# Feed-forward up-projection reworked: operand tiles in fixed rings, units run one at a time instead of in pairs, and the first unit pair's prologue adapted to both

A Trainium2 kernel in Tile, reviewed for correctness before it was run.

## The reference

~~~python
import jax, jax.numpy as jnp
from jax import lax
import numpy as np
D_MODEL = 1024
BATCH = 1
SEQ = 1024
DEPTH = 2
N_A = DEPTH // 2
N_B = DEPTH - N_A
MEM_LEN = 256
MEM_HEADS = 4
MEM_DH = D_MODEL // (2 * MEM_HEADS)
MEM_WIDTH = MEM_HEADS * MEM_DH
GLA_HEADS = 4
GLA_DV = D_MODEL // (2 * GLA_HEADS)
GLA_DK = GLA_DV // 2
GLA_QK = GLA_HEADS * GLA_DK
GLA_V = GLA_HEADS * GLA_DV
GLA_RANK = 16
GLA_TAU = 16.0
GLA_CHUNK = 64
NSA_HEADS = 8
NSA_GROUPS = 2
NSA_HPG = NSA_HEADS // NSA_GROUPS
NSA_DH = D_MODEL // (2 * NSA_HEADS)
NSA_WIDTH = NSA_HEADS * NSA_DH
KV_WIDTH = NSA_GROUPS * NSA_DH
CMP_BLOCK = 32
CMP_STRIDE = 16
CMP_HIDDEN = 256
SEL_BLOCK = 64
SEL_TOPN = 16
WINDOW = 512
Q_BLOCK = 128
FFN_DIM = ((8 * D_MODEL // 3 + 127) // 128) * 128
CONV_WIDTH = 3
EPS = 1e-6
A_PROJ = 2 * GLA_QK + 2 * GLA_V + GLA_RANK + MEM_WIDTH
B_PROJ = NSA_WIDTH + 3 * NSA_HEADS + MEM_WIDTH
SHARED_KV_PROJ = 6 * KV_WIDTH
kernel_name = 'yoco_gla_nsa_hybrid'
F32 = jnp.float32
def rmsnorm(x, g):
    xf = x.astype(F32)
    y = xf * lax.rsqrt(jnp.mean(xf * xf, axis=-1, keepdims=True) + EPS)
    return y.astype(x.dtype) * g
def split_cols(z, widths):
    idx = [int(i) for i in np.cumsum(widths)[:-1]]
    return jnp.split(z, idx, axis=-1)
def masked_softmax(s, mask):
    s = jnp.where(mask, s.astype(F32), -jnp.inf)
    m = jnp.max(s, axis=-1, keepdims=True)
    m = jnp.where(jnp.isfinite(m), m, 0.0)
    e = jnp.exp(s - m)
    return e / jnp.maximum(jnp.sum(e, axis=-1, keepdims=True), 1e-30)
def alibi_slopes(n):
    return jnp.exp2(-8.0 * jnp.arange(1, n + 1, dtype=F32) / n)
def mem_attend(mq, mem_k, mem_v):
    B, T, _ = mq.shape
    qh = mq.reshape(B, T, MEM_HEADS, MEM_DH) * (MEM_DH ** -0.5)
    s = jnp.einsum('bthd,bmhd->bhtm', qh, mem_k)
    p = jax.nn.softmax(s.astype(F32), axis=-1).astype(mem_v.dtype)
    return jnp.einsum('bhtm,bmhd->bthd', p, mem_v).reshape(B, T, MEM_WIDTH)
def gla_chunked(q, k, v, log_a):
    B, T, H, DK = q.shape
    DV = v.shape[-1]
    C = GLA_CHUNK
    NC = T // C
    def chunks(a):
        return a.astype(F32).reshape(B, NC, C, H, a.shape[-1]).transpose(1, 0, 3, 2, 4)
    causal = jnp.tril(jnp.ones((C, C), dtype=bool))[:, :, None]
    def step(S, inp):
        qc, kc, vc, gc = inp
        b = jnp.cumsum(gc, axis=2)
        b_last = b[:, :, -1:, :]
        o_inter = jnp.einsum('bhtd,bhde->bhte', qc * jnp.exp(b), S)
        decay = jnp.exp(jnp.where(causal, b[:, :, :, None, :] - b[:, :, None, :, :], -jnp.inf))
        attn = jnp.einsum('bhtd,bhsd,bhtsd->bhts', qc, kc, decay)
        o = o_inter + jnp.einsum('bhts,bhse->bhte', attn, vc)
        S = jnp.exp(b_last[:, :, 0, :])[..., None] * S + jnp.einsum('bhsd,bhse->bhde', kc * jnp.exp(b_last - b), vc)
        return S, o
    S0 = jnp.zeros((B, H, DK, DV), F32)
    _, o = lax.scan(step, S0, (chunks(q), chunks(k), chunks(v), chunks(log_a)))
    return o.transpose(1, 0, 3, 2, 4).reshape(B, T, H, DV)
def gla_layer_mix(h, mem_k, mem_v, w_in, w_alpha, b_alpha, g_head, w_out):
    B, T, _ = h.shape
    q, k, v, r, alr, mq = split_cols(h @ w_in, [GLA_QK, GLA_QK, GLA_V, GLA_V, GLA_RANK, MEM_WIDTH])
    q = q.reshape(B, T, GLA_HEADS, GLA_DK) * (GLA_DK ** -0.5)
    k = k.reshape(B, T, GLA_HEADS, GLA_DK)
    v = v.reshape(B, T, GLA_HEADS, GLA_DV)
    log_a = jax.nn.log_sigmoid((alr @ w_alpha + b_alpha).astype(F32)) / GLA_TAU
    log_a = log_a.reshape(B, T, GLA_HEADS, GLA_DK)
    o = gla_chunked(q, k, v, log_a).astype(h.dtype)
    o = rmsnorm(o, g_head).reshape(B, T, GLA_V) * jax.nn.silu(r)
    m = mem_attend(mq, mem_k, mem_v)
    return jnp.concatenate([o, m], axis=-1) @ w_out
def compress_blocks(a, pe, w1, w2):
    B, T, G, DH = a.shape
    n_sub = CMP_BLOCK // CMP_STRIDE
    sub = a.reshape(B, T // CMP_STRIDE, CMP_STRIDE, G, DH)
    ncmp = T // CMP_STRIDE - n_sub + 1
    blocks = jnp.concatenate([sub[:, i:i + ncmp] for i in range(n_sub)], axis=2)
    blocks = blocks + pe[:, None, :]
    flat = blocks.transpose(0, 1, 3, 2, 4).reshape(B, ncmp, G, CMP_BLOCK * DH)
    return jax.nn.gelu(flat @ w1) @ w2
def nsa_shared_kv(x, g_kv, w_kv, pe_k, pe_v, w_ck1, w_ck2, w_cv1, w_cv2):
    B, T, _ = x.shape
    kv = (rmsnorm(x, g_kv) @ w_kv).reshape(B, T, 6, NSA_GROUPS, NSA_DH)
    k_c, v_c, k_s, v_s, k_w, v_w = [kv[:, :, i] for i in range(6)]
    return (compress_blocks(k_c, pe_k, w_ck1, w_ck2), compress_blocks(v_c, pe_v, w_cv1, w_cv2),
            k_s, v_s, k_w, v_w)
def selection_overlap(ncmp, ns):
    cs = jnp.arange(ncmp) * CMP_STRIDE
    ss = jnp.arange(ns) * SEL_BLOCK
    ov = jnp.minimum(cs[:, None] + CMP_BLOCK, ss[None, :] + SEL_BLOCK) - jnp.maximum(cs[:, None], ss[None, :])
    return jnp.clip(ov, 0, None).astype(F32) / CMP_BLOCK
def nsa_attend(q, gates, k_cmp, v_cmp, k_slc, v_slc, k_win, v_win):
    B, T, H, DH = q.shape
    G, HPG = NSA_GROUPS, NSA_HPG
    nqb = T // Q_BLOCK
    ncmp = k_cmp.shape[1]
    ns = T // SEL_BLOCK
    n_sel = min(SEL_TOPN, ns)
    slope = alibi_slopes(H).reshape(G, HPG)[None, None, :, :, None]
    cmp_end = jnp.arange(ncmp) * CMP_STRIDE + CMP_BLOCK - 1
    overlap = selection_overlap(ncmp, ns)
    def to_blocks(a):
        return a.reshape(B, ns, SEL_BLOCK, G, DH).transpose(0, 3, 1, 2, 4)
    ks_b, vs_b = to_blocks(k_slc), to_blocks(v_slc)
    pad = ((0, 0), (WINDOW, 0), (0, 0), (0, 0))
    kw_pad, vw_pad = jnp.pad(k_win, pad), jnp.pad(v_win, pad)
    gather = jax.vmap(jax.vmap(lambda blocks, ix: blocks[ix]))
    sel_off = jnp.arange(SEL_BLOCK)
    win_off = jnp.arange(Q_BLOCK + WINDOW)
    blk = jnp.arange(ns)
    def one_block(inp):
        qi, gi, bi = inp
        t = bi * Q_BLOCK + jnp.arange(Q_BLOCK)
        dist_c = (t[:, None] - cmp_end[None, :])
        s = jnp.einsum('bqghd,bngd->bqghn', qi, k_cmp).astype(F32) - slope * dist_c.astype(F32)[None, :, None, None, :]
        p_c = masked_softmax(s, (dist_c >= 0)[None, :, None, None, :])
        o_c = jnp.einsum('bqghn,bngd->bqghd', p_c.astype(v_cmp.dtype), v_cmp)
        cur = t // SEL_BLOCK
        imp = jnp.einsum('bqghn,nj->bqgj', p_c, overlap)
        valid = (blk[None, :] <= cur[:, None])[None, :, None, :]
        forced = ((blk[None, :] == 0) | (blk[None, :] == cur[:, None]) | (blk[None, :] == cur[:, None] - 1))[None, :, None, :]
        imp = jnp.where(forced, jnp.inf, jnp.where(valid, imp, -jnp.inf))
        _, idx = lax.top_k(imp, n_sel)
        idx = idx.transpose(0, 2, 1, 3)
        kg = gather(ks_b, idx).reshape(B, G, Q_BLOCK, n_sel * SEL_BLOCK, DH)
        vg = gather(vs_b, idx).reshape(B, G, Q_BLOCK, n_sel * SEL_BLOCK, DH)
        pos = (idx[..., None] * SEL_BLOCK + sel_off).reshape(B, G, Q_BLOCK, n_sel * SEL_BLOCK)
        dist_s = (t[None, None, :, None] - pos).transpose(0, 2, 1, 3)[:, :, :, None, :]
        s = jnp.einsum('bqghd,bgqsd->bqghs', qi, kg).astype(F32) - slope * dist_s.astype(F32)
        p_s = masked_softmax(s, dist_s >= 0)
        o_s = jnp.einsum('bqghs,bgqsd->bqghd', p_s.astype(vg.dtype), vg)
        start = bi * Q_BLOCK
        kw = lax.dynamic_slice_in_dim(kw_pad, start, Q_BLOCK + WINDOW, axis=1)
        vw = lax.dynamic_slice_in_dim(vw_pad, start, Q_BLOCK + WINDOW, axis=1)
        kpos = start - WINDOW + win_off
        dist_w = t[:, None] - kpos[None, :]
        mask_w = ((dist_w >= 0) & (dist_w < WINDOW) & (kpos >= 0)[None, :])[None, :, None, None, :]
        s = jnp.einsum('bqghd,bkgd->bqghk', qi, kw).astype(F32) - slope * dist_w.astype(F32)[None, :, None, None, :]
        p_w = masked_softmax(s, mask_w)
        o_w = jnp.einsum('bqghk,bkgd->bqghd', p_w.astype(vw.dtype), vw)
        return gi[..., 0:1] * o_c + gi[..., 1:2] * o_s + gi[..., 2:3] * o_w
    qb = q.reshape(B, nqb, Q_BLOCK, G, HPG, DH).transpose(1, 0, 2, 3, 4, 5)
    gb = gates.reshape(B, nqb, Q_BLOCK, G, HPG, 3).transpose(1, 0, 2, 3, 4, 5).astype(q.dtype)
    out = lax.map(one_block, (qb, gb, jnp.arange(nqb)))
    return out.transpose(1, 0, 2, 3, 4, 5).reshape(B, T, H * DH)
def nsa_layer_mix(h, shared, mem_k, mem_v, w_in, w_out):
    B, T, _ = h.shape
    q, gl, mq = split_cols(h @ w_in, [NSA_WIDTH, 3 * NSA_HEADS, MEM_WIDTH])
    q = q.reshape(B, T, NSA_HEADS, NSA_DH) * (NSA_DH ** -0.5)
    gates = jax.nn.sigmoid(gl.reshape(B, T, NSA_HEADS, 3))
    o = nsa_attend(q, gates, *shared)
    m = mem_attend(mq, mem_k, mem_v)
    return jnp.concatenate([o, m], axis=-1) @ w_out
def conv_ffn(h, w_up, conv_w, conv_b, w_down):
    T = h.shape[1]
    a, b = jnp.split(h @ w_up, 2, axis=-1)
    a_pad = jnp.pad(a, ((0, 0), (CONV_WIDTH - 1, 0), (0, 0)))
    a = sum(a_pad[:, j:j + T] * conv_w[j] for j in range(CONV_WIDTH)) + conv_b
    return (jax.nn.silu(a) * b) @ w_down
def setup_inputs(seed: int = 0) -> dict:
    key = jax.random.key(seed)
    ks = jax.random.split(key, 26)
    def nrm(k, shape, scale):
        return jax.random.normal(k, shape, F32) * scale
    def gain(k, shape):
        return 1.0 + 0.02 * jax.random.normal(k, shape, F32)
    D = D_MODEL
    return {
        'x': nrm(ks[0], (BATCH, SEQ, D), 1.0),
        'mem': nrm(ks[1], (BATCH, MEM_LEN, D), 1.0),
        'g_mix': gain(ks[2], (DEPTH, D)),
        'g_ffn': gain(ks[3], (DEPTH, D)),
        'g_mem': gain(ks[4], (DEPTH, D)),
        'w_mem_kv': nrm(ks[5], (DEPTH, D, 2 * MEM_WIDTH), D ** -0.5),
        'w_up': nrm(ks[6], (DEPTH, D, 2 * FFN_DIM), D ** -0.5),
        'conv_w': nrm(ks[7], (DEPTH, CONV_WIDTH, FFN_DIM), CONV_WIDTH ** -0.5),
        'conv_b': nrm(ks[8], (DEPTH, FFN_DIM), 0.01),
        'w_down': nrm(ks[9], (DEPTH, FFN_DIM, D), FFN_DIM ** -0.5),
        'a_w_in': nrm(ks[10], (N_A, D, A_PROJ), D ** -0.5),
        'a_w_alpha': nrm(ks[11], (N_A, GLA_RANK, GLA_QK), GLA_RANK ** -0.5),
        'a_b_alpha': nrm(ks[12], (N_A, GLA_QK), 0.01),
        'a_g_head': gain(ks[13], (N_A, GLA_DV)),
        'a_w_out': nrm(ks[14], (N_A, GLA_V + MEM_WIDTH, D), (GLA_V + MEM_WIDTH) ** -0.5),
        'g_kv': gain(ks[15], (D,)),
        'w_kv': nrm(ks[16], (D, SHARED_KV_PROJ), D ** -0.5),
        'pe_k': nrm(ks[17], (CMP_BLOCK, NSA_DH), 0.1),
        'pe_v': nrm(ks[18], (CMP_BLOCK, NSA_DH), 0.1),
        'w_ck1': nrm(ks[19], (CMP_BLOCK * NSA_DH, CMP_HIDDEN), (CMP_BLOCK * NSA_DH) ** -0.5),
        'w_ck2': nrm(ks[20], (CMP_HIDDEN, NSA_DH), CMP_HIDDEN ** -0.5),
        'w_cv1': nrm(ks[21], (CMP_BLOCK * NSA_DH, CMP_HIDDEN), (CMP_BLOCK * NSA_DH) ** -0.5),
        'w_cv2': nrm(ks[22], (CMP_HIDDEN, NSA_DH), CMP_HIDDEN ** -0.5),
        'b_w_in': nrm(ks[23], (N_B, D, B_PROJ), D ** -0.5),
        'b_w_out': nrm(ks[24], (N_B, NSA_WIDTH + MEM_WIDTH, D), (NSA_WIDTH + MEM_WIDTH) ** -0.5),
        'g_final': gain(ks[25], (D,)),
    }
def reference(x, mem, g_mix, g_ffn, g_mem, w_mem_kv, w_up, conv_w, conv_b, w_down,
              a_w_in, a_w_alpha, a_b_alpha, a_g_head, a_w_out,
              g_kv, w_kv, pe_k, pe_v, w_ck1, w_ck2, w_cv1, w_cv2,
              b_w_in, b_w_out, g_final):
    B, M, _ = mem.shape
    shared = None
    for l in range(DEPTH):
        if l == N_A:
            shared = nsa_shared_kv(x, g_kv, w_kv, pe_k, pe_v, w_ck1, w_ck2, w_cv1, w_cv2)
        mkv = (rmsnorm(mem, g_mem[l]) @ w_mem_kv[l]).reshape(B, M, 2, MEM_HEADS, MEM_DH)
        mem_k, mem_v = mkv[:, :, 0], mkv[:, :, 1]
        h = rmsnorm(x, g_mix[l])
        if l < N_A:
            x = x + gla_layer_mix(h, mem_k, mem_v, a_w_in[l], a_w_alpha[l], a_b_alpha[l], a_g_head[l], a_w_out[l])
        else:
            j = l - N_A
            x = x + nsa_layer_mix(h, shared, mem_k, mem_v, b_w_in[j], b_w_out[j])
        x = x + conv_ffn(rmsnorm(x, g_ffn[l]), w_up[l], conv_w[l], conv_b[l], w_down[l])
    return rmsnorm(x, g_final)
_drawn_inputs = setup_inputs
def setup_inputs(seed=0):
    import zlib
    import numpy as np
    out = dict(_drawn_inputs(seed))
    spreads = {}
    factors = {'g_mix': 2.741,
     'g_ffn': 2.956,
     'g_mem': 8.0,
     'conv_b': 8.0,
     'a_b_alpha': 8.0,
     'a_g_head': 5.801,
     'g_kv': 8.0,
     'pe_k': 8.0,
     'pe_v': 23.076,
     'g_final': 7.853}
    for name, (base, spread) in spreads.items():
        noise = np.random.default_rng([zlib.crc32(name.encode()), seed]).standard_normal(out[name].shape)
        drawn = base * np.exp(spread * noise) if base else spread * noise
        out[name] = __import__('jax').numpy.asarray(drawn.astype(out[name].dtype))
    for name, factor in factors.items():
        out[name] = (out[name] * factor).astype(out[name].dtype)
    return out
~~~

## The kernel before

This version passed the check below.

Parts that the change does not touch are left out, as marked.

~~~python
from contextlib import ExitStack
import concourse.bass as bass
import concourse.tile as tile
from concourse import mybir
from concourse._compat import with_exitstack
F32 = mybir.dt.float32
F32R = mybir.dt.float32r
U8 = mybir.dt.uint8
AF = mybir.ActivationFunctionType
ALU = mybir.AluOpType
AX = mybir.AxisListType
P = 128
D = 1024
KT = 8
T = 1024
HT = 512
NF = 22
EPS = 1e-6
NEG = -1e30
LEVELS = (64, 32, 16, 8, 4, 2, 1)
C_MIX, C_FFN, C_MEM, C_KV, C_FIN, C_HEAD = 0, 16, 32, 48, 56, 64
C_CW = 65
C_CB = C_CW + 2 * NF * 3
C_ALL = C_CB + 2 * NF
K_ID, K_U, K_S, K_W, K_C = 0, 128, 256, 1280, 1920
K_ALL = 2104
# ... lines 27 to 53 left out
):
    nc = tc.nc
    cp = ctx.enter_context(tc.tile_pool(name="cp", bufs=1))
    wp = ctx.enter_context(tc.tile_pool(name="wp", bufs=1))
    sp = ctx.enter_context(tc.tile_pool(name="sp", bufs=4))
    pp = ctx.enter_context(tc.tile_pool(name="pp", bufs=8, space=bass.MemoryType.PSUM))
    dp = ctx.enter_context(tc.tile_pool(name="dp", bufs=1, space=bass.MemoryType.DRAM))
    count = [0]
    def nm(s):
        count[0] += 1
        return f"{s}_{count[0]}"
    def U(dt=F32, s="u"):
        return wp.tile([P, HT], dt, tag="u", name=nm(s), bufs=10)
    def V(dt=F32, s="v"):
        return wp.tile([P, 2 * HT], dt, tag="v", name=nm(s), bufs=34)
    def PS(s="ps"):
        return pp.tile([P, HT], F32, tag="ps", name=nm(s))
    def S(shape, dt=F32, s="s", bufs=4):
        return sp.tile(list(shape), dt, tag=s, name=nm(s), bufs=bufs)
# ... lines 73 to 99 left out
    cs = cp.tile([P, C_ALL], F32, name="cs")
    nc.gpsimd.dma_start(cs, cst)
    idu = cp.tile([P, 2 * P], F32, name="idu")
    ident = idu[:, K_ID : K_ID + P]
    umat = idu[:, K_U : K_U + P]
    on_d = cp.tile([P, P], F32, name="on_d")
    nc.vector.memset(on_d, 1.0 / D)
    on_h = cp.tile([P, P], F32, name="on_h")
    nc.vector.memset(on_h, 1.0 / P)
    epsc = cp.tile([P, 1], F32, name="epsc")
    nc.vector.memset(epsc, EPS)
    onec = cp.tile([P, 1], F32, name="onec")
    nc.vector.memset(onec, 1.0)
    LN_EXP = "natural_log_exp_and_others"
    nc.scalar.preload_act_table_set(LN_EXP)
    def follow(n, after, reason):
        tc.add_manual_dep(
# ... lines 117 to 125 left out
    def wrl(s, n=1024):
        return wp.tile([P, n], F32R, tag="wrl", name=nm(s), bufs=6)
    def wraw(src, n=1024, s="w", gain=None):
        raw = wp.tile([P, n], F32, tag="raw", name=nm(s), bufs=4)
# ... lines 130 to 133 left out
    last_raw = [None]
    def scaled(raw, c, k, eng=None):
        rv = raw.rearrange("p (k c) -> p k c", k=k)
        g = cs[:, c : c + k].unsqueeze(2).broadcast_to(list(rv.shape))
        (eng or nc.vector).tensor_tensor(rv, rv, g, ALU.mult)
    def wload(src, n=1024, s="w", gain=None):
        return wsplit(wraw(src, n, s, gain), n, s)
    def wsplit(raw, n=1024, s="w"):
        wr, wl = wrl(s + "r", n), wrl(s + "l", n)
        nc.scalar.activation(wr, raw, AF.Copy)
# ... lines 144 to 203 left out
    class Norm:
        def __init__(self, width=HT, pool=True):
            self.eng = (nc.gpsimd if pool else nc.vector, nc.vector)
            self.acc = [None, None]
# ... lines 208 to 247 left out
    class MemKV:
        def __init__(self, l):
            self.l = l
        def load(self, eng):
            M = 256
# ... lines 253 to 264 left out
        def square(self, eng):
            M = 256
# ... lines 267 to 275 left out
        def norm(self):
            M = 256
# ... lines 278 to 283 left out
        def project(self):
            M = 256
# ... lines 286 to 321 left out
    om_d = dp.tile([KT, P, T], F32, name="om_d")
    x_r = dp.tile([KT, P, T], F32, name="x_r")
    g_d = dp.tile([NF, P, T], F32, name="g_d")
    PRE = 6
    pre_d = dp.tile([2 * PRE, P, HT], F32, name="pre_d")
    class MemHead:
# ... lines 328 to 333 left out
        def scores(self):
            M = 256
# ... lines 336 to 369 left out
        def turn(self):
            M = 256
# ... lines 372 to 408 left out
    def mem_query(mkv, jobs, att, gain=None):
        for hd, wsrc, hh in jobs:
            w = wtile(wsrc, "wmq", gain)
            for half, h in hh:
                m = MemHead(mkv, hd, half)
                yield from m.query(w, h)
                att.heads.append(m)
    def beside(dense, att, first, every):
        for n, y in enumerate(dense):
            yield y
# ... lines 419 to 439 left out
    def second_half(op, wsrc, xsrc, nn, gc):
# ... lines 441 to 445 left out
        B = {}
# ... lines 447 to 464 left out
    def blocks1(norm, gc, B):
# ... lines 466 to 488 left out
        for j in range(4):
            B[3].append(rl(hi[j][:, b], s="B"))
        yield "3"
    wal = cp.tile([65, 256], F32, name="wal")
    umask = cp.tile([P, len(LEVELS), 64], U8, name="umask")
    ind = cp.tile([P, 2], F32, name="ind")
# ... lines 495 to 497 left out
    def mix_a():
        mkv = MemKV(0)
        mkv.load(nc.sync)
        state = [None]
        last_x = [None]
# ... lines 503 to 518 left out
        def first_norm(half, h, xt):
            get = (lambda k: xt[k]) if half == 0 else reload(x, 1, nc.gpsimd)
            yield from gained(get, xt[-1], C_MIX, h)
        def qkv_a(h, after=None):
            kt, qt = V(s="gk"), V(s="gq")
            for q, t in enumerate((kt, qt)):
                for hp in range(2):
                    w = wtile(a_w[2 * (1 - q) + hp], "wqk")
# ... lines 527 to 539 left out
            for k2 in range(4):
                wr, wl = wload(a_wv[k2], s="wv")
                for i in range(2):
                    k = 2 * k2 + i
                    r = wr[:, hs(i)]
                    lo = wl[:, hs(i)]
                    for c in range(4):
                        hr, hl = h[k][0][:, c * P : (c + 1) * P], h[k][1][:, c * P : (c + 1) * P]
                        mm(pv[c], hr, r, start=(k == 0), stop=False)
                        mm(pv[c], hr, lo, start=False, stop=False)
                        mm(pv[c], hl, r, start=False, stop=(k == KT - 1))
                yield 5.2
# ... lines 552 to 558 left out
        def gate_gen(h, sr):
# ... lines 560 to 567 left out
            for t in srv:
                last = nc.scalar.activation(t, t, AF.Silu)
            back_to_exp(last)
        def blocks(t, n):
            return t.rearrange("p (k n) -> p k n", n=n)
        def gla(half, kt, qt, vt, aT, sr):
            A = [V(s="A") for _ in range(2)]
# ... lines 575 to 590 left out
            for o in range(8):
                mm(pd[:, 2 * o : 2 * o + 2], qk[:, o * P : (o + 1) * P], ind, start=True, stop=True)
            dd = S([P, 16], s="dd", bufs=2)
            nc.scalar.activation(dd, pd[:, 0:16], AF.Copy)
            yield 0.9
            b = V(s="b")
            for j in range(2):
                pb = PS("b")
                for i in range(4):
                    o = j * HT + i * P
                    mm(pb[:, i * P : (i + 1) * P], la[:, o : o + P], umat, start=True, stop=True)
                nc.scalar.activation(b[:, hs(j)], pb, AF.Copy)
                yield 0.9
            def lev(L):
                d = V(s="dec")
                bv = b.rearrange("p (k u l) -> p k u l", u=2, l=L)
                dv = d.rearrange("p (k u l) -> p k u l", u=2, l=L)
                n = 2 * HT // (2 * L)
                end = bv[:, :, 0, L - 1 : L].broadcast_to([P, n, L])
                nc.vector.tensor_tensor(dv[:, :, 0, :], end, bv[:, :, 0, :], ALU.subtract)
                nc.vector.tensor_tensor(dv[:, :, 1, :], bv[:, :, 1, :], end, ALU.subtract)
                nc.scalar.activation(d, d, AF.Exp)
                z = V(s="z")
# ... lines 614 to 625 left out
            for j in range(2):
# ... lines 627 to 631 left out
                )
            for n, L in enumerate(LEVELS):
                if n + 2 < len(LEVELS):
                    ready.append(lev(LEVELS[n + 2]))
                d, z = ready[n]
# ... lines 637 to 654 left out
            nc.scalar.activation(qe, b, AF.Exp)
            dl = S([P, 8], s="dl", bufs=2)
            nc.vector.tensor_copy(dl, blocks(qe, P)[:, :, P - 1])
            nc.vector.tensor_tensor(qe, qe, qt, ALU.mult)
            kd = V(s="kd")
            end = blocks(b, P)[:, :, P - 1 : P].broadcast_to([P, 8, P])
            nc.vector.tensor_tensor(blocks(kd, P), end, blocks(b, P), ALU.subtract)
            nc.scalar.activation(kd, kd, AF.Exp)
            nc.vector.tensor_tensor(kd, kd, kt, ALU.mult)
            kT = V(s="kT")
            for j in range(2):
                pk = PS("kdT")
                for i in range(4):
                    o = j * HT + i * P
                    nc.tensor.transpose(pk[:, i * P : (i + 1) * P], kd[:, o : o + P], ident)
                nc.scalar.activation(kT[:, hs(j)], pk, AF.Copy)
                yield 0.5
            for j in range(2):
                po = [PS("go") for _ in range(2)]
                for c2 in range(2):
                    c = 2 * j + c2
                    last = half == 1 and c == 3
                    first = state[0] is None
                    v = vt[c]
                    if not last:
                        pst = PS("st")
                        for hp in range(2):
# ... lines 682 to 689 left out
                    for p in range(2):
                        for hp in range(2):
                            o = c * 256 + hp * P
                            oo = c2 * 256 + hp * P
                            hd = 2 * hp + p
                            if not first:
                                mm(
                                    po[p][:, oo : oo + P],
# ... lines 698 to 702 left out
                            mm(
                                po[p][:, oo : oo + P],
                                v[:, hd * P : (hd + 1) * P],
                                A[j][:, (c2 * 4 + hp * 2 + p) * P : (c2 * 4 + hp * 2 + p + 1) * P],
                                start=first,
                                stop=True,
                            )
                    yield 2.6
                    if last:
                        continue
                    new = S([P, 2, P], s="state", bufs=2)
                    for hp in range(2):
                        for p in range(2):
                            pr = slice(p * 64, p * 64 + 64)
                            add = pst[pr, hp * 256 + p * P : hp * 256 + (p + 1) * P]
                            if first:
                                nc.vector.tensor_copy(new[pr, hp, :], add)
                            else:
                                nc.vector.scalar_tensor_tensor(
                                    new[pr, hp, :],
# ... lines 723 to 729 left out
                for p in range(2):
# ... lines 731 to 743 left out
                    for hp in range(2):
# ... lines 745 to 747 left out
                        nc.vector.tensor_tensor(av, av, sv, ALU.mult)
                        t0 = half * HT + j * 256
                        nc.gpsimd.dma_start(
                            om_d[hd, :, t0 : t0 + 256].rearrange("p (c t) -> p c t", c=2), av
                        )
        nn = [Norm(), Norm()]
        self_out = []
        h = [[], []]
        xt = [[], []]
        def start():
            yield from stats(0, xt[0])
            yield from first_norm(0, h[0], xt[0])
        pj, st = mkv.project(), start()
        for g, n in ((pj, 1), (st, 4), (pj, 1), (st, 8 - 4), (pj, 1), (st, 1), (pj, 1)):
            drain(take(g, n))
        weave((pj, 16.0), (st, 16.0))
        follow(nc.gpsimd.dma_start(idu, kst[:, : 2 * P]), last_raw[0], "order")
        follow(nc.gpsimd.dma_start(wal, w_alpha), last_x[0], "order")
        mf = U(s="mskf")
        follow(nc.gpsimd.dma_start(mf[:, :448], msk), last_x[0], "order")
        nc.gpsimd.tensor_copy(umask, mf[:, :448].rearrange("p (l u) -> p l u", u=64))
        weave((qkv_a(h[0], last_x[0]), 45.0), (stats(1, xt[1]), 12.0))
        om0 = []
        op0 = out_proj(a_wo, 0, x, nn[0], om0)
        for half in range(2):
            sr = []
            def fill():
                jobs = [(hd, a_w[8 + hd], [(half, h[half])]) for hd in range(4)]
                yield from gate_gen(h[half], sr)
                att = Attend(4)
                if half == 0:
                    both = blend(
                        (mem_query(mkv, jobs, att), 21.0), (later(15.0, first_norm(1, h[1], xt[1])), 15.0 + 10.0)
                    )
                    yield from beside(both, att, 4, 3)
                    yield from beside(qkv_a(h[1]), att, 0, 3)
                else:
                    yield from beside(mem_query(mkv, jobs, att), att, 4, 3)
                    yield from beside(om_prep(0, om0), att, 3, 5)
                    yield from beside(take(op0, 16), att, 0, 3)
                yield from att.rest()
            weave((gla(half, *self_out[half], sr), (40.0, 36.0)[half]), (fill(), (101.0, 84.0)[half]))
        return second_half(op0, a_wo, x, nn, C_FFN)
    x_d = dp.tile([KT, P, T], F32, name="x_d")
    ffn_mem = []
    def ffn(l, blocks_, after):
        B, rest = blocks_
        segs = [(0, HT), (HT, HT)]
        ends = segs if l == 0 else [(0, HT), (HT, HT // 2), (HT + HT // 2, HT // 2)]
        nn = [Norm(w) for _, w in ends]
        silu = [None]
        class Up:
            def __init__(self, i, early):
                self.i, self.early = i, early
                self.A = {}
            def load(self):
                self.raw = []
                for k in range(2):
                    t = wp.tile([P, 1024], F32, tag="raw", name=nm("wu"), bufs=4)
                    nc.sync.dma_start(t[:, :HT], w_up[l, self.i, :, hs(k)])
                    nc.sync.dma_start(t[:, HT:], w_up[l, NF + self.i, :, hs(k)])
                    self.raw.append(t)
            def split(self, keys, src, own=False):
                n = len(keys)
                if own:
                    hi, lo = V(F32R, "Ah"), V(F32R, "Al")
                elif n == 2:
                    hi, lo = wrl("Ah"), wrl("Al")
                else:
                    t = wrl("A")
                    hi, lo = t[:, :HT], t[:, HT:]
                nc.scalar.activation(hi, src, AF.Copy)
                nc.vector.tensor_tensor(lo, src, f(hi), ALU.subtract)
                for j, key in enumerate(keys):
                    self.A[key] = hi[:, hs(j)], lo[:, hs(j)]
            def direct1(self):
                self.split((1,), self.raw[0][:, hs(0)])
            def direct24(self):
                if self.early:
                    self.split((4,), self.raw[1][:, hs(1)])
                else:
                    self.split((2, 4), self.raw[1])
            def sums(self):
                (a0, b0), (a1, b1) = ((t[:, hs(0)], t[:, hs(1)]) for t in self.raw)
                tt = nc.gpsimd.tensor_tensor
                tt(b1, b0, b1, ALU.add)
                tt(b0, a0, b0, ALU.subtract)
                tt(a0, b1, a0, ALU.subtract)
                tt(a1, a1, a0, ALU.subtract)
            def split67(self, own=True):
                self.split((6, 7), self.raw[0], own)
            def split35(self):
                self.split((3, 5), self.raw[1], not self.early)
            def product(self, ps, r, first, stop):
                hi, lo = self.A[r]
                for j in range(4):
                    wr, wl = hi[:, j * P : (j + 1) * P], lo[:, j * P : (j + 1) * P]
                    hr, hl = B[r][j]
                    mm(ps, wr, hr, start=(first and j == 0), stop=False, skip_group_check=True)
                    mm(ps, wr, hl, start=False, stop=False, skip_group_check=True)
                    mm(ps, wl, hr, start=False, stop=(stop and j == 3), skip_group_check=True)
            def pre(self):
                self.split((1, 2), wraw(w_up[l, self.i], s="wa"))
                self.p1()
                nc.scalar.dma_start(pre_d[2 * self.i], self.s1)
                self.product(self.X, 2, False, True)
                t = U(s="a0")
                nc.scalar.activation(t, self.X, AF.Copy)
                nc.scalar.dma_start(pre_d[2 * self.i + 1], t)
            def again(self):
                self.s1, self.X = U(s="s1"), U(s="a0")
                nc.sync.dma_start(self.s1, pre_d[2 * self.i])
                nc.sync.dma_start(self.X, pre_d[2 * self.i + 1])
            def p1(self):
                self.X = PS("fx")
                self.product(self.X, 1, True, True)
                self.s1 = U(s="s1")
                nc.scalar.activation(self.s1, self.X, AF.Copy)
            def p2(self):
                self.product(self.X, 2, False, True)
                self.taps0()
            def p6(self):
                self.Y = PS("fy")
                self.product(self.Y, 6, True, True)
                self.q = U(s="q")
                nc.vector.tensor_tensor(self.q, self.Y, self.s1, ALU.add)
            def p7(self):
                self.product(self.Y, 7, False, True)
                self.t = U(s="t")
                nc.vector.tensor_tensor(self.t, self.Y, self.s1, ALU.add)
            def p5(self):
                self.W = PS("fw")
                self.product(self.W, 5, True, True)
                nc.vector.tensor_tensor(self.t, self.W, self.t, ALU.add)
            def p4(self):
                self.product(self.Y, 4, False, True)
                nc.vector.tensor_tensor(self.s1, self.Y, self.s1, ALU.add)
                nc.vector.tensor_tensor(self.c[0], self.c[0], self.s1, ALU.mult)
                nc.sync.dma_start(g_d[self.i, :, hs(0)], self.c[0])
            def p3(self):
                self.product(self.W, 3, False, True)
                nc.vector.tensor_tensor(self.q, self.W, self.q, ALU.add)
            def taps(self, src, edge):
                cw = C_CW + (l * NF + self.i) * 3
                c = U(s="fc")
                nc.scalar.activation(c, src, AF.Identity, bias=col(C_CB + l * NF + self.i), scale=col(cw + 2))
                for tap, sh in ((1, 1), (0, 2)):
                    nc.vector.scalar_tensor_tensor(
                        c[:, sh:], src[:, : HT - sh], col(cw + tap), c[:, sh:], ALU.mult, ALU.add
                    )
                    if edge is not None:
                        nc.vector.scalar_tensor_tensor(
                            c[:, :sh], edge[:, 2 - sh :], col(cw + tap), c[:, :sh], ALU.mult, ALU.add
                        )
                return c
            def taps0(self):
                self.edge = S([P, 2], s="edge", bufs=3)
                nc.scalar.activation(self.edge, self.X[:, HT - 2 :], AF.Copy)
                self.c = [self.taps(self.X, None)]
            def act0(self):
                self.act(0)
            def act(self, half):
                silu[0] = nc.scalar.activation(self.c[half], self.c[half], AF.Silu)
            def end(self):
                self.c.append(self.taps(self.q, self.edge))
                self.act(1)
                nc.vector.tensor_tensor(self.c[1], self.c[1], self.t, ALU.mult)
                nc.sync.dma_start(g_d[self.i, :, hs(1)], self.c[1])
        us = [Up(i, i < PRE) for i in range(NF)]
        def each(group, *whats):
            for what in whats:
                for u in group:
                    getattr(u, what)()
        def run(group, last, then):
            full = [u for u in group if not u.early]
            early = [u for u in group if u.early]
            first = early + full
            each(then, "load")
            each(early, "again")
            each(full, "p1")
            each(last, "end")
            each(early, "p6")
            each(full, "p6")
            each([u for u in then if not u.early], "direct1")
            each(then, "direct24")
            if early:
                each(early, "p7", "taps0")
            each(full, "p2", "p7")
            each(first, "act0")
            each(then, "sums")
            each(first, "p5")
            each(then, "split67")
            each(first, "p4")
            each(first, "p3")
            each(then, "split35")
        groups = [us[:2]] + [[us[i], us[PRE + i - 2]] for i in range(2, PRE)]
        groups += [[u] for u in us[2 * PRE - 2 :]]
        us[0].pre()
        us[1].pre()
        next(rest)
        for u in us[2:PRE]:
            u.pre()
        pair, then = groups[:2]
        each(pair, "load", "direct24")
        next(rest)
        each(pair, "again", "sums")
        for u in pair:
            u.split67(False)
        each(pair, "p6", "p7", "taps0")
        next(rest)
        each(pair, "act0", "split35", "p5")
        next(rest)
        each(then, "load")
        each(then[1:], "direct1")
        each(then, "direct24")
        each(pair, "p4")
        next(rest)
        each(then, "sums", "split67")
        each(pair, "p3")
        each(then, "split35")
        last = pair
        for n in range(1, len(groups)):
            run(groups[n], last, groups[n + 1] if n + 1 < len(groups) else [])
            last = groups[n]
        each(last, "end")
        for k in range(KT):
            xs[k] = None
        def load_down(fs, own):
            out_ = []
            for i in fs:
                raw = V(s="gi")
                nc.sync.dma_start(raw, g_d[i])
                gr, gl = V(F32R, "gr"), V(F32R, "gl")
                nc.scalar.activation(gr, raw, AF.Copy)
                nc.vector.tensor_tensor(gl, raw, f(gr), ALU.subtract)
                wraw_ = wraw(w_down[l, i], s="wd")
                wr, wl = (V(F32R, "wdr"), V(F32R, "wdl")) if own else (wrl("wdr"), wrl("wdl"))
                nc.scalar.activation(wr, wraw_, AF.Copy)
                nc.vector.tensor_tensor(wl, wraw_, f(wr), ALU.subtract)
                out_.append((gr, gl, wr, wl))
            return out_
        def down(ops, last):
            n = len(ops)
            for si, (t0, width) in enumerate(ends if last else segs):
                half = t0 // HT
                for m in range(KT):
                    ps = PS("dn")[:, :width]
                    for a, (gr, gl, wr, wl) in enumerate(ops):
                        c = slice(m * P, (m + 1) * P)
                        t = slice(t0, t0 + width)
                        mm(ps, wr[:, c], gr[:, t], start=(a == 0), stop=False)
                        mm(ps, wr[:, c], gl[:, t], start=False, stop=False)
                        mm(ps, wl[:, c], gr[:, t], start=False, stop=(a == n - 1))
                    if xs[m] is None:
                        xs[m] = V(s="x")
                        nc.sync.dma_start(xs[m], x_r[m])
                    xv = xs[m][:, t0 : t0 + width]
                    nc.vector.tensor_tensor(xv, ps, xv, ALU.add)
                    if last:
                        if l == 1 and m == KT - 1:
                            nn[si].add_last(xv)
                        else:
                            nn[si].add(xv)
                        if l == 0:
                            nc.scalar.dma_start(x_d[m, :, hs(half)], xv)
                    yield 0.65 * n * width / HT
        chunks = [(0, 1)] + [(i, i + 1, i + 2) for i in range(2, 20, 3)] + [(20, 21)]
        for n, fs in enumerate(chunks):
            ops = load_down(fs, n % 2 == 1)
            if n == len(chunks) - 1:
                break
            if l == 0 and n == len(chunks) - 2:
                ffn_mem.append(MemKV(1))
                ffn_mem[0].load(nc.sync)
                ffn_mem[0].square(nc.gpsimd)
            drain(down(ops, False))
# ... lines 1024 to 1029 left out
    def after_ffn0(d, nn, segs=None):
        hh = [[], []]
        def prep(half):
            yield 3.0 * (1 - half)
            rs = nn[half].done()
            yield 1.0
            yield from gained(lambda k: xs[k][:, hs(half)], rs, None, hh[half], (1, 3, 5, 7))
        def rest():
            yield from d
# ... lines 1039 to 1043 left out
    def mix_b(mkv, h):
        G_KV, G_B = C_KV, C_MIX + 8
        def halves(w, evac, name):
            for half in range(2):
                ps = PS(name)
                yield from projg(ps, w, h[half])
                evac(half, ps)
        pe_t = S([P, 2, 16], s="pe", bufs=1)
        nc.gpsimd.dma_start(pe_t, pe)
        ckt = [[V(s="ck") for _ in range(2)] for _ in range(2)]
        for pair in ckt:
            for t in pair:
                nc.gpsimd.memset(t, 0.0)
        def comp_in(kind, half, ps):
# ... lines 1058 to 1075 left out
        for half in range(2):
# ... lines 1077 to 1084 left out
            gsb.append(t)
        c2 = S([P, 256], s="praw", bufs=1).rearrange("p (k c) -> p k c", k=2)
        nc.gpsimd.dma_start(c2, w_c2)
        fold = cp.tile([64, 24], F32, name="fold")
        nc.vector.tensor_tensor(fold, ident[0:64, 0:24], ident[0:64, 32:56], ALU.add)
        ope = cp.tile([P, 8, 24], F32, name="ope")
        pg = PS("gateT")
        for qt in range(8):
            t = gsb[qt // 4][0:64, (qt % 4) * P : (qt % 4 + 1) * P]
            mm(pg[:, qt * 24 : (qt + 1) * 24], t, fold, start=True, stop=True)
        opf = ope.rearrange("p a b -> p (a b)")
        nc.vector.tensor_scalar(opf, pg[:, :192], -87.0, None, ALU.max)
        nc.scalar.activation(opf, opf, AF.Exp, scale=-1.0)
        nc.vector.tensor_scalar(opf, opf, 1.0, None, ALU.add)
        hid = [S([P, 2, P], s="state", bufs=2) for i in range(2)]
        rows = [slice(0, 64), slice(64, 128)]
        kr = [[V(F32R, "kr") for _ in range(2)] for _ in range(2)]
        kl = [[V(F32R, "kl") for _ in range(2)] for _ in range(2)]
        def keys(kind):
            def evac(half, ps):
                for g in range(2):
                    r, a, b = kr[kind][g], rows[g], rows[1 - g]
                    nc.scalar.activation(r[a, hs(half)], ps[a, :], AF.Copy)
                    lo = kl[kind][g]
                    nc.vector.tensor_tensor(lo[a, hs(half)], ps[a, :], f(r)[a, hs(half)], ALU.subtract)
                    nc.gpsimd.tensor_copy(r[b, hs(half)], f(r)[a, hs(half)])
                    nc.gpsimd.tensor_copy(lo[b, hs(half)], f(lo)[a, hs(half)])
            return evac
        def dense_keys():
            for kind in range(2):
                yield from halves(wtile(kv_w[2 + kind], "wks", G_KV), keys(kind), "ks")
        def compress():
            for kind in range(2):
                ph = [PS("hid") for _ in range(2)]
                for u in range(4):
                    raw = wraw(w_c1[kind, u], s="wc1").rearrange("p (j c) -> p j c", j=4)
                    for j4 in range(4):
                        j = 4 * u + j4
                        rhs = ckt[kind][j // 8][:, (j % 8) * P : (j % 8 + 1) * P]
                        for ht in range(2):
                            mm(ph[ht][:, :P], raw[:, j4, ht * P : (ht + 1) * P], rhs, start=(j == 0), stop=(j == 15))
                    yield 1.8
                for ht in range(2):
                    nc.scalar.activation(hid[kind][:, ht, :], ph[ht][:, :P], AF.Copy)
            for kind in range(2):
                last = nc.scalar.activation(hid[kind], hid[kind], AF.Gelu_apprx_tanh)
            back_to_exp(last)
        mem_jobs = [(hd, b_w[4 + hd], [(half, h[half]) for half in range(2)]) for hd in range(4)]
        att = Attend(8)
# ... lines 1134 to 1137 left out
        weave((mem_all(), 76.0), (compress(), 15.0))
        kcr = [S([P, 2, P], F32R, s="state", bufs=2) for _ in range(2)]
        vc = S([P, P], s="vcmp", bufs=1)
        for t in kcr:
            nc.gpsimd.memset(f(t), 0.0)
# ... lines 1143 to 1146 left out
        for g in range(2):
            for ht in range(2):
# ... lines 1149 to 1154 left out
                )
        for g, t in enumerate(kcr):
            pk = ps[0:64, g * 64 : g * 64 + 64]
            nc.scalar.activation(t[0:64, 0, 0:64], pk, AF.Copy)
# ... lines 1159 to 1161 left out
        kss = wp.tile([P, 1024], F32, tag="wrl", name=nm("kss"), bufs=6)
        ksw = wp.tile([P, 1024], F32, tag="raw", name=nm("ksw"), bufs=4)
# ... lines 1164 to 1180 left out
        def values(half, cs_):
            pv = [PS("nv") for _ in cs_]
            for k2 in range(4):
                wr, wl = wload(kv_v[k2], n=512, s="wnv", gain=(G_KV + 2 * k2, 2, nc.gpsimd if half else nc.vector))
                for i in range(2):
                    k = 2 * k2 + i
                    r = wr[:, i * 256 : (i + 1) * 256]
                    lo = wl[:, i * 256 : (i + 1) * 256]
                    for ps, c in zip(pv, cs_):
                        hr, hl = h[half][k][0][:, c * P : (c + 1) * P], h[half][k][1][:, c * P : (c + 1) * P]
                        o = ps[:, :256]
                        mm(o, hr, r, start=(k == 0), stop=False)
                        mm(o, hr, lo, start=False, stop=False)
                        mm(o, hl, r, start=False, stop=(k == KT - 1))
                    yield 0.65 * len(cs_)
            for ps, c in zip(pv, cs_):
                if val[half] is None:
                    val[half] = V(s="val")
                nc.scalar.activation(val[half][:, c * 256 : (c + 1) * 256], ps[:, :256], AF.Copy)
# ... lines 1200 to 1209 left out
        def split_keys(n):
            return [n] if n <= 4 else [(n + 1) // 2 if n != 7 else 4, n // 2 if n != 7 else 3]
        class Unit:
            def __init__(self, u, qt):
                self.u, self.qt = u, qt
            def first(self):
                u, qt = self.u, self.qt
                g = u // 2
                nw = min(qt + 1, 5)
                ncmp = 32 if qt < 4 else 64
                self.ncmp = ncmp
                mn = S([P, 2, 5], s="nmn", bufs=4)
                sm = S([P, 2, 3], s="nsm", bufs=4)
                self.sc = []
                for i in range(2):
# ... lines 1225 to 1228 left out
                    ss = V(s="ss")
                    sw = ss[:, 384:] if qt < 3 else V(s="sw")
                    oc = self.oc = 384 if qt < 3 else 640
                    self.sc.append((ss, sw))
                    def bias(ps, ap, out, init, acc):
                        nc.vector.tensor_tensor_reduce(out, ps, ap, -slope, init, ALU.add, ALU.min, acc)
                    for br, (t, n) in enumerate(((ss, qt + 1), (sw, nw))):
                        kg = kr[br][g]
                        lg = kl[br][g]
# ... lines 1238 to 1240 left out
                        parts = split_keys(n)
                        for pi, part in enumerate(parts):
                            w = part * P
                            ps = PS("sc")
                            mm(ps[:, :w], q, kg[:, t0 + o : t0 + o + w], start=True, stop=False)
                            mm(ps[:, :w], q, lg[:, t0 + o : t0 + o + w], start=False, stop=True)
                            base = (7 - qt) * P if br == 0 else (5 - n) * P
                            kb = (kss, ksw)[br]
                            acc = mn[:, i, 2 * br + pi : 2 * br + pi + 1]
                            bias(ps[:, :w], kb[:, base + o : base + o + w], t[:, o : o + w], init, acc)
                            init = acc
                            o += w
                            if br == 1 and pi == len(parts) - 1:
                                co = w
                                if co + P > HT:
                                    ps = PS("sc")
                                    co = 0
# ... lines 1258 to 1266 left out
                        if br == 1:
                            src = sw[:, oc : oc + P]
                            nc.scalar.activation(src, src, AF.Exp, bias=mn[:, i, 4:5], scale=-1.0, accum_out=sm[:, i, 0:1])
                rc = S([P, 2, 3], s="nrc", bufs=4)
                smf, rcf = sm.rearrange("p a b -> p (a b)"), rc.rearrange("p a b -> p (a b)")
                nc.vector.scalar_tensor_tensor(rcf, smf, 1e-30, ope[:, qt, 6 * u : 6 * u + 6], ALU.max, ALU.mult)
                nc.vector.reciprocal(rcf, rcf)
                for i in range(2):
                    ss, sw = self.sc[i]
                    for br, src in ((1, ss[:, : (qt + 1) * P]), (2, sw[:, : nw * P]), (0, sw[:, oc : oc + ncmp])):
                        if br == 0:
                            nc.gpsimd.tensor_scalar(src, src, rc[:, i, br : br + 1], None, ALU.mult)
                        elif br == 2 and i == 0:
                            nc.scalar.activation(src, src, AF.Copy, scale=rc[:, i, br : br + 1])
                        else:
                            nc.vector.tensor_scalar(src, src, rc[:, i, br : br + 1], None, ALU.mult)
            def second(self):
# ... lines 1284 to 1293 left out
                last = [(len(items) - 1) // 2, len(items) // 2 - 1]
                def turn(n, two):
                    px = PS("npt")
                    for a, (br, k, o) in enumerate(two):
# ... lines 1298 to 1321 left out
                LAG, RUN = 3, 2
# ... lines 1323 to 1347 left out
        gq = dense_queries((2, 3))
        def early():
            yield from values(1, (0, 1))
            yield from values(1, (2, 3))
# ... lines 1352 to 1473 left out
def kernel(**inputs):
# ... lines 1475 to 1482 left out
    for name, a in laid.items():
        arrays[f"in_{name}_dram"] = a
        args.append(nc.dram_tensor(f"in_{name}_dram", a.shape, _mybir.dt.from_np(a.dtype), kind="ExternalInput").ap())
    args.append(nc.dram_tensor("out_0_dram", (KT, P, T), _mybir.dt.float32, kind="ExternalOutput").ap())
# ... lines 1487 to 1492 left out
~~~

## The change

The seven-product up-projection should stop allocating fresh weight tiles for every channel block. A few rings of tiles (`raw`, `one`, `two`, `s67`, `s35`) are taken once and reused alternately, filling exactly the slots available. The main loop now handles one block at a time with a lookahead of one, alternating full blocks with those whose first two products were precomputed. For the precomputed blocks P5 is issued before P7 and its vector add is deferred to `fold`, which keeps the tensor engine fed.

~~~diff
--- before.py
+++ after.py
@@ -795,50 +795,59 @@
         segs = [(0, HT), (HT, HT)]
         ends = segs if l == 0 else [(0, HT), (HT, HT // 2), (HT + HT // 2, HT // 2)]
         nn = [Norm(w) for _, w in ends]
         silu = [None]
+        ring = {}
+        def slot(what, n, make):
+            if what not in ring:
+                ring[what] = [make() for _ in range(n)]
+                turn[what] = 0
+            turn[what] += 1
+            return ring[what][turn[what] % n]
+        turn = {}
+        def raws():
+            return [wp.tile([P, 1024], F32, tag="raw", name=nm("wu"), bufs=4) for _ in range(2)]
         class Up:
             def __init__(self, i, early):
                 self.i, self.early = i, early
                 self.A = {}
+                self.s1 = None
             def load(self):
-                self.raw = []
-                for k in range(2):
-                    t = wp.tile([P, 1024], F32, tag="raw", name=nm("wu"), bufs=4)
+                self.raw = slot("raw", 2, raws)
+                for k, t in enumerate(self.raw):
                     nc.sync.dma_start(t[:, :HT], w_up[l, self.i, :, hs(k)])
                     nc.sync.dma_start(t[:, HT:], w_up[l, NF + self.i, :, hs(k)])
-                    self.raw.append(t)
-            def split(self, keys, src, own=False):
-                n = len(keys)
-                if own:
-                    hi, lo = V(F32R, "Ah"), V(F32R, "Al")
-                elif n == 2:
-                    hi, lo = wrl("Ah"), wrl("Al")
+            def split(self, keys, src, to):
+                if len(keys) == 1:
+                    hi, lo = to[:, :HT], to[:, HT:]
                 else:
-                    t = wrl("A")
-                    hi, lo = t[:, :HT], t[:, HT:]
+                    hi, lo = to
                 nc.scalar.activation(hi, src, AF.Copy)
                 nc.vector.tensor_tensor(lo, src, f(hi), ALU.subtract)
                 for j, key in enumerate(keys):
                     self.A[key] = hi[:, hs(j)], lo[:, hs(j)]
-            def direct1(self):
-                self.split((1,), self.raw[0][:, hs(0)])
-            def direct24(self):
+            def direct(self):
+                one = slot("one", 2, lambda: wrl("A"))
                 if self.early:
-                    self.split((4,), self.raw[1][:, hs(1)])
+                    self.split((4,), self.raw[1][:, hs(1)], one)
                 else:
-                    self.split((2, 4), self.raw[1])
+                    self.split((1,), self.raw[0][:, hs(0)], one)
+                    self.split((2, 4), self.raw[1], slot("two", 2, lambda: (wrl("Ah"), wrl("Al"))))
             def sums(self):
                 (a0, b0), (a1, b1) = ((t[:, hs(0)], t[:, hs(1)]) for t in self.raw)
                 tt = nc.gpsimd.tensor_tensor
                 tt(b1, b0, b1, ALU.add)
                 tt(b0, a0, b0, ALU.subtract)
                 tt(a0, b1, a0, ALU.subtract)
                 tt(a1, a1, a0, ALU.subtract)
-            def split67(self, own=True):
-                self.split((6, 7), self.raw[0], own)
+            def split67(self):
+                self.split((6, 7), self.raw[0], slot("s67", 2, lambda: (V(F32R, "Ah"), V(F32R, "Al"))))
             def split35(self):
-                self.split((3, 5), self.raw[1], not self.early)
+                if self.early:
+                    to = slot("two", 2, lambda: (wrl("Ah"), wrl("Al")))
+                else:
+                    to = slot("s35", 1, lambda: (V(F32R, "Ah"), V(F32R, "Al")))
+                self.split((3, 5), self.raw[1], to)
             def product(self, ps, r, first, stop):
                 hi, lo = self.A[r]
                 for j in range(4):
                     wr, wl = hi[:, j * P : (j + 1) * P], lo[:, j * P : (j + 1) * P]
@@ -846,9 +855,9 @@
                     mm(ps, wr, hr, start=(first and j == 0), stop=False, skip_group_check=True)
                     mm(ps, wr, hl, start=False, stop=False, skip_group_check=True)
                     mm(ps, wl, hr, start=False, stop=(stop and j == 3), skip_group_check=True)
             def pre(self):
-                self.split((1, 2), wraw(w_up[l, self.i], s="wa"))
+                self.split((1, 2), wraw(w_up[l, self.i], s="wa"), (wrl("Ah"), wrl("Al")))
                 self.p1()
                 nc.scalar.dma_start(pre_d[2 * self.i], self.s1)
                 self.product(self.X, 2, False, True)
                 t = U(s="a0")
@@ -874,11 +883,14 @@
             def p7(self):
                 self.product(self.Y, 7, False, True)
                 self.t = U(s="t")
                 nc.vector.tensor_tensor(self.t, self.Y, self.s1, ALU.add)
-            def p5(self):
+            def p5(self, now=True):
                 self.W = PS("fw")
                 self.product(self.W, 5, True, True)
+                if now:
+                    self.fold()
+            def fold(self):
                 nc.vector.tensor_tensor(self.t, self.W, self.t, ALU.add)
             def p4(self):
                 self.product(self.Y, 4, False, True)
                 nc.vector.tensor_tensor(self.s1, self.Y, self.s1, ALU.add)
@@ -917,59 +929,66 @@
         def each(group, *whats):
             for what in whats:
                 for u in group:
                     getattr(u, what)()
-        def run(group, last, then):
-            full = [u for u in group if not u.early]
-            early = [u for u in group if u.early]
-            first = early + full
-            each(then, "load")
-            each(early, "again")
-            each(full, "p1")
-            each(last, "end")
-            each(early, "p6")
-            each(full, "p6")
-            each([u for u in then if not u.early], "direct1")
-            each(then, "direct24")
-            if early:
-                each(early, "p7", "taps0")
-            each(full, "p2", "p7")
-            each(first, "act0")
-            each(then, "sums")
-            each(first, "p5")
-            each(then, "split67")
-            each(first, "p4")
-            each(first, "p3")
-            each(then, "split35")
-        groups = [us[:2]] + [[us[i], us[PRE + i - 2]] for i in range(2, PRE)]
-        groups += [[u] for u in us[2 * PRE - 2 :]]
+        def run(u, last, then):
+            nxt = [then] if then is not None else []
+            each(nxt, "load")
+            if u.early:
+                u.again()
+                each(last, "end")
+                u.p6()
+                each(nxt, "direct")
+                u.p5(False)
+                u.p7()
+                u.taps0()
+                u.fold()
+                u.act0()
+                each(nxt, "sums", "p1")
+            else:
+                if u.s1 is None:
+                    u.p1()
+                each(last, "end")
+                u.p6()
+                each(nxt, "direct")
+                u.p2()
+                u.p7()
+                u.act0()
+                each(nxt, "sums")
+                u.p5()
+            each(nxt, "split67")
+            u.p4()
+            u.p3()
+            each(nxt, "split35")
+        order = []
+        for i in range(2, PRE):
+            order += [us[PRE + i - 2], us[i]]
+        order += us[2 * PRE - 2 :] + [None]
         us[0].pre()
         us[1].pre()
         next(rest)
         for u in us[2:PRE]:
             u.pre()
-        pair, then = groups[:2]
-        each(pair, "load", "direct24")
+        pair = us[:2]
+        each(pair, "load", "direct")
         next(rest)
-        each(pair, "again", "sums")
-        for u in pair:
-            u.split67(False)
-        each(pair, "p6", "p7", "taps0")
+        each(pair, "again", "sums", "split67", "p6", "p7", "taps0")
         next(rest)
         each(pair, "act0", "split35", "p5")
         next(rest)
-        each(then, "load")
-        each(then[1:], "direct1")
-        each(then, "direct24")
+        then = order[0]
+        then.load()
+        then.direct()
         each(pair, "p4")
         next(rest)
-        each(then, "sums", "split67")
+        then.sums()
+        then.split67()
         each(pair, "p3")
-        each(then, "split35")
+        then.split35()
         last = pair
-        for n in range(1, len(groups)):
-            run(groups[n], last, groups[n + 1] if n + 1 < len(groups) else [])
-            last = groups[n]
+        for u, then in zip(order, order[1:]):
+            run(u, last, then)
+            last = [u]
         each(last, "end")
         for k in range(KT):
             xs[k] = None
         def load_down(fs, own):
~~~

## The check

The check is the build for the chip, then a run in the instruction-level simulator with its race detector on. The run must end, and the outputs must be finite and agree with the reference within bounds. The ways it can end:

A. it passes
B. a data race: two accesses to the same memory (SBUF, PSUM or DRAM) that nothing orders, a PSUM bank conflict among them
C. a semaphore race: a wait that different increments can meet, or an increment or clear that is not ordered with a wait and can change what the wait sees
D. deadlock or hang: instructions wait on each other for ever, whether the build finds the cycle, the simulator stops, or the run times out
E. NaN or inf turns up in an output or on the way
F. wrong values: finite, but they differ from the reference by more than the check allows
G. a read of memory that was never written or still holds another tile's data, or an access out of bounds
H. the build refuses the kernel: no space, an operand or instruction that the hardware rules do not allow, or a check of the builder such as low-precision accumulation
I. the chip stops the program with an error

## The review, before the run

**Ring reuse, the main risk.** Before, each split wrote a fresh tile, so a late reader kept its data until it had read. Now `slot` hands back the same tile object. A rewrite placed ahead of a pending read in program order simply replaces the data. Dependency tracking follows program order and cannot restore it. Every `A[key]` must therefore be read before its ring returns to that tile.

`turn` starts at 0 and is incremented before use, so with n=2 the calls return index 1, 0, 1, 0.

**Main loop.** One block is in flight with one block of lookahead.
- `run(us[6], pair, us[2])`: `us[2].direct` takes `one`[0], while `us[6]` holds `one`[1] and `two`[1]. `us[2].split35` takes `two`[0] after `us[6].p3`.
- `run(us[2], [us[6]], us[7])`: `us[7].direct` takes `one`[1] and `two`[1], both already consumed.
- Full after full (`us[10]`, `us[11]`) alternates in the same way.
- `s35` has one set, rewritten only after the previous block's `p3`. `s67` is rewritten after `p6` and `p7`.

Two sets suffice here.

**Prologue.** Two blocks are in flight and a third is looked ahead.
- `each(pair, "load", "direct")`: `us[0]` key 4 goes to `one`[1], `us[1]` key 4 to `one`[0].
- `each(pair, "act0", "split35", "p5")`: both are early, so `us[0]` keys (3,5) go to `two`[1] and `us[1]`'s to `two`[0].
- `then.direct()` for `us[6]` is the third call on both rings. It writes key 1 into `one`[1] and keys (2,4) into `two`[1].
- Only afterwards come `each(pair, "p4")` and, later, `each(pair, "p3")`.

So `us[0].p4` reads `self.A[4]`, which now contains `us[6]`'s A11. `us[0].p3` reads `self.A[3]`, which now contains `us[6]`'s A12. P5 was emitted earlier and is right. `us[1]` is right, since index 0 is next rewritten inside `run`.

The old prologue also placed the next group's direct splits before `p4`. Fresh tiles made those splits wait for a slot, and the matmuls could proceed meanwhile. That protection is gone.

Consequence: block 0's gate `b` is wrong for tokens 0–511 (`p4`). Its `q` is wrong for tokens 512–1023 (`p3`). That is 128 of 2816 hidden channels over all tokens, in both layers, with errors as large as the values. Roughly 1/22 of the hidden energy is corrupted, so the down-projection is off by tens of percent. Everything remains finite and written.

**Races.** The rewrite is ordered after earlier accesses, and the later matmuls are ordered after the rewrite. Nothing is unordered; the order itself is the wrong one.

**Slots.** `raw`: 2×2 = 4 of 4. `wrl`: 2 + 4 = 6 of 6. `pre` uses both tags only before the rings fill, and `load_down` only after their last use. `s67` + `s35` is 6 `v` tiles, equal to the old steady peak of 4 + 2. The pair's `split67` now sits in `v` while `rest` is still producing B, where it formerly used `wrl`. The hidden body of `blocks1` leaves a small risk of running out of slots at build.

**Raw tiles.** `us[6].load` rewrites `us[0]`'s raw set after `split35` has read it. `direct` precedes `sums`, so A11, A12 and A22 are read before being overwritten. Safe.

**Algebra and PSUM.** `p5(False)`, `p7`, `fold` still gives t = P6+P7+s1+P5. `p3` accumulates into W after `fold` has read it, and the Trainium skill's PSUM page allows a synchronised read of a partial sum. Y and W are separate tiles padded to their own banks. Safe.

**P1 control.** `self.s1 = None` makes `us[6]` and `us[11]` onward run `p1` once. `us[7]`–`us[10]` get it from the preceding early run. No block skips or repeats it. `order` covers blocks 2–21 once.

**Shapes and dtypes.** `one` is split into two 512-column halves, and `two`, `s67` and `s35` are (hi, lo) pairs of 1024 columns. These match the sources.

Least trusted place: `then.direct()` standing before `each(pair, "p4")` and `each(pair, "p3")` with rings of two.

A 3%, B 1%, C 0.5%, D 9%, E 1%, F 83%, G 1%, H 1%, I 0.5%.

Forecast: F.

## The result

The version gave wrong values.

~~~text
output 0 (1, 1024, 1024): relative error 4.615e-01 (under 2e-2 is asked for); farthest at (0, 212, 569): 24.63119888305664 for 1.1709436178207397
~~~

## Why

The fault lies in the prologue for the first pair of blocks. Two rings of two sets, `one` and `two`, are each asked for a third set while the first one is still needed.

`slot` sets `turn[what] = 0`, adds one before use and returns `ring[what][turn[what] % n]`. With n = 2, successive calls return index 1, 0, 1, 0. It returns the same tile object again, so a write through it replaces the contents for every later reader.

The calls made before the main loop count out as follows:
- `each(pair, "load", "direct")`: both blocks are early. Key 4 of `us[0]` goes to `one`[1], and key 4 of `us[1]` to `one`[0].
- `each(pair, "act0", "split35", "p5")`: keys (3, 5) of `us[0]` go to `two`[1], and those of `us[1]` to `two`[0]. P5 is emitted here, while the data is right.
- `then = order[0]` is `us[6]`, a full block. `then.direct()` makes the third call on both rings. It writes key 1 of `us[6]` into `one`[1] and keys (2, 4) into `two`[1].
- `each(pair, "p4")` follows, and after the next `next(rest)` comes `each(pair, "p3")`.

`us[0].A[4]` and `us[0].A[3]` still point at those tiles. `us[0].p4` therefore multiplies by the A11 of `us[6]`, and `us[0].p3` by its A12. The splits are ordered before the later matmuls, as the code is written. The race detector has nothing to report, and every byte read has been written.

P4 enters `self.s1`, which multiplies `self.c[0]`, and the product is stored to `g_d[0, :, hs(0)]`. P3 enters `self.q`, whose taps and activation, multiplied by `self.t`, are stored to `g_d[0, :, hs(1)]`. So 128 of 22 × 128 hidden channels are wrong over all 1024 tokens. `ring` is created anew in each call of `ffn`, so both layers are hit. The down-projection spreads this over all output columns. A finite relative error of 4.615e-01 fits, and so does a farthest element at token 212, which `p4` reaches directly in each layer.

The old prologue also put the next group's direct splits before `p4` and `p3`. There each split had a newly allocated tile, which could not take a slot until the old tile's readers were done.

In the main loop the rings are large enough. `us[2].direct` and `us[2].split35` take index 0, which `us[1]` has finished with. `us[7].direct` takes index 1 only after `us[6]` has used it, and so on. The single `s35` set is rewritten only after the previous full block's `p3`.

No repair is shown. One that the code supports, not run, moves the third request behind the last reader:

```
then = order[0]
then.load()
each(pair, "p4")
next(rest)
each(pair, "p3")
then.direct()
then.sums()
then.split67()
then.split35()
```

`then.direct()` must stay ahead of `then.sums()`, which overwrites the raw tiles in place. That is why the whole tail moves. A third set per ring would not fit: `one` (2) and `two` (4) already fill the six buffers of tag `wrl`. By the code, the move cures the overwrite, because the new split then waits for the reads of `p4` and `p3`. Its cost in time is not shown.

The deferred `fold`, the `self.s1` test and the `s67` and `s35` rings play no part in this overwrite. The new `order` matters only in that its first block, `us[6]`, is full, so that its `direct` takes from `two` as well as from `one`.

Nothing run isolates block 0. The exact size of the error cannot be derived, because the construction of `B` is left out. A second, smaller fault in the same change is not excluded.

## On a chip

The fault would give the same kind of wrong result on a chip, silently, because the overwriting split comes before the matmuls that need the old contents and is properly ordered with them. This rests on the kernel's code; no chip run is shown.

## The review in hindsight

The review named both the place and the letter. The deciding step was to count the ring calls through the prologue instead of relying on the steady loop: "`then.direct()` for `us[6]` is the third call on both rings", set against the later `each(pair, "p4")` and `each(pair, "p3")`. It then separated what was still right (P5, already emitted, and `us[1]`, on index 0) from what was not.

It also explained why the same statement order had been harmless before: a fresh tile waits for a slot, while a reused tile object is overwritten.

Its estimate of "tens of percent" agrees with the reported 4.615e-01, though the step through "1/22 of the hidden energy" is rough. No flaw touches the verdict.

## What to carry to other kernels

When fresh tile allocations are replaced by a fixed ring of reused tile objects, slot waiting no longer protects late readers, and the order of the code alone decides what they see. Count the ring calls through the prologue and the epilogue as well as the steady loop, and check that the last read of each entry comes before the call that returns it again. A ring of two that suits one block in flight and one of lookahead is too small where two blocks are in flight and a third is prepared before the first block's last read of its entry. A clean race report does not clear such a change, since the overwrite is properly ordered.
